# A change to a kernel

A Trainium2 kernel in Tile for eight cores. Each change is traced through the code before it is run; then its result is given, and at the end why.

## The inputs

From the reference program:

~~~python
D_MODEL = 1024
BATCH = 1
SEQ = 512
DEPTH = 2
D_MIX = D_MODEL
A_WIDTH = D_MIX // 2
B_WIDTH = D_MIX - A_WIDTH
A_HEADS = 4
A_HEAD_DIM = A_WIDTH // A_HEADS
CHUNK = 128
B_HEADS = 4
B_VAL_DIM = B_WIDTH // B_HEADS
B_KEY_DIM = B_VAL_DIM // 2
QK_WIDTH = B_HEADS * B_KEY_DIM
GATE_RANK = 16
GATE_NORMALIZER = 16.0
N_IN = 2 * A_WIDTH + 2 * QK_WIDTH + 2 * B_WIDTH + 2 * GATE_RANK
D_FF = 2816
CONV_WIDTH = 3
EPS = 1e-6
kernel_name = "hybrid_gmlp_gla_convffn_encoder"
_drawn_inputs = setup_float32
def setup_float32(seed: int = 0) -> dict:
    key = jax.random.key(0)
    ks = jax.random.split(key, 20)
    f32 = jnp.float32
    nrm = lambda k, shape, scale: jax.random.normal(k, shape, f32) * scale
    return {
        "x": nrm(ks[0], (BATCH, SEQ, D_MODEL), 1.0),
        "g_mix": 1.0 + nrm(ks[1], (DEPTH, D_MODEL), 0.02),
        "w_in": nrm(ks[2], (DEPTH, D_MODEL, N_IN), D_MODEL ** -0.5),
        "w_s": nrm(ks[3], (DEPTH, A_HEADS, CHUNK, CHUNK), CHUNK ** -0.5),
        "b_s": 1.0 + nrm(ks[4], (DEPTH, A_HEADS, CHUNK), 0.1),
        "ln_g": 1.0 + nrm(ks[5], (DEPTH, A_HEADS, A_HEAD_DIM), 0.02),
        "ln_b": nrm(ks[6], (DEPTH, A_HEADS, A_HEAD_DIM), 0.02),
        "w_gate_f": nrm(ks[7], (DEPTH, GATE_RANK, QK_WIDTH), GATE_RANK ** -0.5),
        "b_gate_f": nrm(ks[8], (DEPTH, QK_WIDTH), 0.1),
        "w_gate_b": nrm(ks[9], (DEPTH, GATE_RANK, QK_WIDTH), GATE_RANK ** -0.5),
        "b_gate_b": nrm(ks[10], (DEPTH, QK_WIDTH), 0.1),
        "g_gla": 1.0 + nrm(ks[11], (DEPTH, B_HEADS, B_VAL_DIM), 0.02),
        "w_out": nrm(ks[12], (DEPTH, D_MIX, D_MODEL), D_MIX ** -0.5),
        "g_ffn": 1.0 + nrm(ks[13], (DEPTH, D_MODEL), 0.02),
        "w_up": nrm(ks[14], (DEPTH, D_MODEL, 2 * D_FF), D_MODEL ** -0.5),
        "conv_w": nrm(ks[15], (DEPTH, CONV_WIDTH, 2 * D_FF), CONV_WIDTH ** -0.5),
        "conv_b": nrm(ks[16], (DEPTH, 2 * D_FF), 0.02),
        "w_down": nrm(ks[17], (DEPTH, D_FF, D_MODEL), D_FF ** -0.5),
        "g_final": 1.0 + nrm(ks[18], (D_MODEL,), 0.02),
    }
def setup_float32(seed=0):
    import zlib
    import numpy as np
    out = dict(_drawn_inputs(seed))
    spreads = {}
    factors = {'ln_g': 4.7,
     'ln_b': 4.745,
     'b_gate_f': 3.6,
     'b_gate_b': 3.343,
     'g_gla': 5.315,
     'g_ffn': 2.988,
     'conv_b': 3.093,
     'g_final': 2.906}
    for name, (base, spread) in spreads.items():
        noise = np.random.default_rng([zlib.crc32(name.encode()), seed]).standard_normal(out[name].shape)
        drawn = base * np.exp(spread * noise) if base else spread * noise
        out[name] = __import__('jax').numpy.asarray(drawn.astype(out[name].dtype))
    for name, factor in factors.items():
        out[name] = (out[name] * factor).astype(out[name].dtype)
    return out
def setup_inputs():
    return {k: jnp.asarray(v).astype(jnp.bfloat16) for k, v in setup_float32(0).items()}
~~~

## The kernel

This version passes the check below. Parts that the changes do not touch are left out, as marked.

~~~python
import ml_dtypes
import numpy as np
import concourse.bass as bass
from concourse import mybir
S = 512
HW_TILES = ((0, 128), (128, 128), (256, 96))
D_FF = 2816
EPS = 1e-6
ALL8 = ("core_a", "core_b", "hbm")
HEAD = ("core_a", "core_b")
LNEXP = "natural_log_exp_and_others"
GELU = "gelu_and_others"
def input_shard_spec():
    return {
        "x": (None, None, ALL8),
        "g_mix": (None, ALL8),
        "g_ffn": (None, ALL8),
        "g_final": (ALL8,),
        "w_out": (None, None, ALL8),
        "w_down": (None, None, ALL8),
        "w_s": (None, HEAD, None, None),
        "b_s": (None, HEAD, None),
# ... lines 23 to 31 left out
    bf = ml_dtypes.bfloat16
# ... lines 33 to 52 left out
def kernel(tc, ins, outs):
    nc = tc.nc
    bf = mybir.dt.bfloat16
    f32 = mybir.dt.float32
    i32 = mybir.dt.int32
    A = mybir.ActivationFunctionType
    O = mybir.AluOpType
    out = outs[0]
    PE, ACT, DVE, POOL, SP = nc.tensor, nc.scalar, nc.vector, nc.gpsimd, nc.sync
# ... lines 62 to 76 left out
    with es:
# ... lines 78 to 80 left out
        wk1 = es.enter_context(tc.sbuf_pool(name="wk1", bufs=1))
        psp = es.enter_context(tc.psum_pool(name="psp", bufs=8))
        def ps(name, dt=f32):
            if dt == f32:
                return psp.tile([128, 512], f32, name=name, tag="ps")
            return psp.tile([128, 1024], dt, name=name, tag="ps")
        E = mybir.EngineType
# ... lines 88 to 91 left out
        wz = cst.tile([128, 512], bf, name="wz")
        DVE.memset(wz[:], 0.0)
        def warm(n):
            p = ps("warm")
            for _ in range(n):
                PE.matmul(p[:], wz[:, 0:128], wz[:], start=True, stop=True)
        warm(6)
        xin = cst.tile([128, 4, 128], bf, name="xin")
        SP.dma_start(out=xin[:], in_=ins["x"][0].rearrange("(n p) c -> p n c", p=128))
        vga = cst.tile([2, 128], bf, name="vga")
        ACT.dma_start(out=vga[:], in_=ins["g_mix"][:, :])
        ident = cst.tile([128, 128], bf, name="ident")
        SP.dma_start(out=ident[:], in_=ident_d[:, :])
        wkr, wq2, wv, wva, wu, wg = [], [], [], [], [], []
        wgate, wo, wupg, wupv, wdn = [], [], [], [], []
        for l in range(2):
            wkr.append(big.tile([128, 8, 96], bf, name=f"wkr{l}"))
            wq2.append(big.tile([128, 8, 128], bf, name=f"wq2{l}"))
            wva.append(big.tile([128, 8, 128], bf, name=f"wva{l}"))
            wv.append(big.tile([128, 8, 128], bf, name=f"wv{l}"))
            wu.append(big.tile([128, 8, 128], bf, name=f"wu{l}"))
            wg.append(big.tile([128, 8, 128], bf, name=f"wg{l}"))
            wo.append(big.tile([128, 2, 4, 128], bf, name=f"wo{l}"))
            wupg.append(big.tile([128, 8, 352], bf, name=f"wupg{l}"))
            wupv.append(big.tile([128, 8, 352], bf, name=f"wupv{l}"))
            wdn.append(big.tile([128, 3, 8, 128], bf, name=f"wdn{l}"))
            t = big.tile([128, 128], bf, name=f"wgate{l}")
            wgate.append(t)
        rT = cst.tile([128, 4, 132], bf, name="rT")
        reset = cst.tile([128, 2, 130], bf, name="reset")
        win = [ins["w_in"][l].rearrange("(k p) c -> p k c", p=128) for l in range(2)]
        def after(ap, src):
            if src is not None:
                POOL.tensor_copy(ap, src)
        def load_gate(l, eng):
            eng.dma_start(out=wgate[l][64:80, 0:64], in_=ins["w_gate_f"][l])
            eng.dma_start(out=wgate[l][80:96, 64:128], in_=ins["w_gate_b"][l])
            eng.dma_start(out=wgate[l][97:98, 0:64], in_=ins["b_gate_f"][l][None, :])
            eng.dma_start(out=wgate[l][97:98, 64:128], in_=ins["b_gate_b"][l][None, :])
        def load_kr(l, src=None):
            after(wkr[l][0:1, 0, 0:1], src)
            SP.dma_start(out=wkr[l][:, :, 64:96], in_=win[l][:, :, 2560:2592])
            SP.dma_start(out=wkr[l][:, :, 0:64], in_=win[l][:, :, bass.ds(head_sp * 64 + 1280, 64)])
        def load_seg(t, l, off, src=None):
            after(t[0:1, 0, 0:1], src)
            SP.dma_start(out=t[:], in_=win[l][:, :, bass.ds(head_sp * 128 + off, 128)])
        def load_u(l, src=None):
            load_seg(wu[l], l, 0, src)
        def load_va(l, src=None):
            load_seg(wva[l], l, 512, src)
        def load_q(l, src=None):
            after(wq2[l][0:1, 0, 0:1], src)
            SP.dma_start(out=wq2[l][:, :, 0:64], in_=win[l][:, :, bass.ds(head_sp * 64 + 1024, 64)])
        def load_v(l, src=None):
            load_seg(wv[l], l, 1536, src)
        def load_g(l, src=None):
            load_seg(wg[l], l, 2048, src)
        def load_wo(l, src=None):
            after(wo[l][0:1, 0, 0, 0:1], src)
            SP.dma_start(
                out=wo[l][:], in_=ins["w_out"][l].rearrange("(a h p) c -> p a h c", a=2, h=4)
            )
        def load_up(l, src=None):
            w = ins["w_up"][l].rearrange("(k p) c -> p k c", p=128)
            after(wupg[l][0:1, 0, 0:1], src)
            SP.dma_start(out=wupg[l][:], in_=w[:, :, bass.ds(pid_sp * 352, 352)])
            SP.dma_start(out=wupv[l][:], in_=w[:, :, bass.ds(pid_sp * 352 + D_FF, 352)])
        def load_dn(l, src=None):
            d = ins["w_down"][l].rearrange("(r q) c -> q r c", r=8)
            after(wdn[l][0:1, 0, 0, 0:1], src)
            for j, (o, n) in enumerate(HW_TILES):
                SP.dma_start(out=wdn[l][0:n, j], in_=d[o : o + n])
        load_kr(0)
        load_q(0)
        ones = cst.tile([128, 128], bf, name="ones")
        DVE.memset(ones[:], 1.0)
        ones_e = cst.tile([128, 128], bf, name="ones_e")
        DVE.memset(ones_e[:], 1.0 / 128)
        eps = cst.tile([128, 1], f32, name="eps")
        DVE.memset(eps[:], EPS)
        c8 = cst.tile([8, 128], bf, name="c8")
        DVE.memset(c8[:], 1.0 / 1024)
        sgn = cst.tile([128, 2], f32, name="sgn")
# ... lines 175 to 178 left out
        xg_all = [big.tile([128, 2, 8, 256], bf, name=f"xgall{i}") for i in range(2)] * 2
        ss_all = [big.tile([8, 2, 256], bf, name=f"ssall{i}") for i in range(4)]
        mix_all = [big.tile([128, 8, 2, 256], bf, name=f"mixall{l}") for l in range(2)]
        hid_all = [big.tile([128, 8, 512], bf, name=f"hid_{j}") for j in range(2)] + [
            big.tile([128, 2, 8, 256], bf, name="hid_2")
        ]
        fin_all = xg_all[0][:].rearrange("p a r f -> p (a r f)").rearrange("p (n r c) -> p n r c", n=4, r=8)
        fss_all = big.tile([128, 2, 8, 2], f32, name="fss_all")
# ... lines 187 to 189 left out
        NSEM = 4 * 4 + 2 * 2 + 2 * 4 + 4
        cc = es.enter_context(
            tc.collective(replica_groups=[list(range(8))], shared_outs=shared, sems=NSEM)
        )
        for t in wgate:
            POOL.memset(t[64:128, :], 0.0)
            POOL.memset(t[96:97, :], 30000.0)
        POOL.memset(rT[64:96, :, 0:2], 0.0)
        POOL.memset(rT[64:96, :, 130:132], 0.0)
        POOL.memset(rT[96:98], 1.0)
        POOL.memset(rT[96:97, :, 2:130], 0.0)
        POOL.memset(reset[:], 1.0)
        POOL.memset(reset[:, :, 0:1], 0.0)
        load_gate(0, ACT)
        sem_i = [0]
        def bcast(dst, src, pattern, acquire):
            sem = cc.sems[sem_i[0]]
            sem_i[0] += 1
            inc = cc.remote_dma_broadcast_einops(dst, src, repeat=pattern, remote_sem=sem)
            cc.wait_inc(sem, inc, acquire=[acquire])
        def rsqrt(dst, src, tmp):
            ACT.activation(tmp, src, A.Ln, bias=eps[0 : src.shape[0], :])
            ACT.activation(dst, tmp, A.Exp, scale=-0.5)
        def send_x(i, add):
            ssrs = []
            sqs = []
            for hf in range(2):
                xg = wk.tile([128, 256], bf, name="xg")
                x_new = add(hf, xg)
                bcast(xg_all[i][:, hf], xg[:], "R p f -> S p R f", xg_all[i][:, hf])
                sq = wk.tile([128, 256], bf, name="sq")
                ACT.activation(sq[:], x_new[:], A.Square)
                sqs.append(sq)
            warm(2)
            for hf in range(2):
                pss = ps("pss")
                PE.matmul(pss[0:1, 0:256], ones[:, 0:1], sqs[hf][:], start=True, stop=True)
                ssr = wk.tile([1, 256], bf, name="ssr")
                DVE.tensor_copy(ssr[:], pss[0:1, 0:256])
                bcast(ss_all[i][:, hf], ssr[:], "R p f -> S (R p) f", ss_all[i][:, hf])
                warm(1 if hf == 0 else 3)
            return xg
        def add_into(xT, pxs, g):
            xTg = [wk1.tile([128, 256], f32, name=f"xTg{hf}") for hf in range(2)]
            xn = [wk.tile([128, 256], f32, name=f"xT{hf}") for hf in range(2)]
            for hf in range(2):
                POOL.tensor_scalar(xTg[hf][:], xT[hf][:], g, None, O.mult)
            def add(hf, xg):
                DVE.scalar_tensor_tensor(xg[:], pxs[hf][:, 0:256], g, xTg[hf][:], O.mult, O.add)
                DVE.tensor_tensor(xn[hf][:], pxs[hf][:, 0:256], xT[hf][:], O.add)
                return xn[hf]
            return xn, add
        def recv_rstd(i, hf, rstd):
            prs = ps("prs")
            PE.matmul(prs[:, 0:256], c8[:], ss_all[i][:, hf], start=True, stop=True)
            rln = wk.tile([128, 256], f32, name="rln")
            rsqrt(rstd[:, hf], prs[:, 0:256], rln[:])
# ... lines 247 to 251 left out
        cga = cst.tile([128, 2], f32, name="cga")
        DVE.tensor_copy(cga[:], pga[:, 0:2])
        xT = [wk.tile([128, 256], f32, name=f"xT{hf}") for hf in range(2)]
        def first(hf, xg):
            src = px0[:, hf * 256 : hf * 256 + 256]
            DVE.tensor_scalar(xg[:], src, cga[:, 0:1], None, O.mult)
            DVE.tensor_copy(xT[hf][:], src)
            return xT[hf]
        mark = send_x(0, first)
        mk = mark[0:1, 0:1]
        load_g(0, mk)
        load_u(0)
        load_va(0)
        load_v(0)
        masks = cst.tile([128, 4, 128], bf, name="masks")
        SP.dma_start(out=masks[:], in_=masks_d[:, :].rearrange("p (a i) -> p a i", a=4))
        tab = cst.tile([128, 5, 6], f32, name="tab")
# ... lines 269 to 272 left out
        ws_raw = cst.tile([128, 2, 128], bf, name="ws_raw")
        SP.dma_start(out=ws_raw[:], in_=ins["w_s"][:, 0].rearrange("l i j -> i l j"))
        bs_row = cst.tile([1, 2, 128], bf, name="bs_row")
        SP.dma_start(out=bs_row[:], in_=ins["b_s"][:, 0, :].unsqueeze(0))
        lng = cst.tile([128, 2, 128], bf, name="lng")
        SP.dma_start(out=lng[:], in_=ins["ln_g"][:, 0, :].unsqueeze(0).broadcast_to([128, 2, 128]))
        lnb = cst.tile([128, 2, 128], bf, name="lnb")
        SP.dma_start(out=lnb[:], in_=ins["ln_b"][:, 0, :].unsqueeze(0).broadcast_to([128, 2, 128]))
        vec = cst.tile([5, 128], bf, name="vec")
# ... lines 282 to 285 left out
        cw = cst.tile([8, 2, 352], bf, name="cw")
# ... lines 287 to 297 left out
        wsT = cst.tile([128, 2, 128], bf, name="wsT")
        cwT = cst.tile([128, 2, 3, 8], f32, name="cwT")
        col = cst.tile([128, 5], f32, name="col")
        ghalf = cst.tile([128, 2], f32, name="ghalf")
        def setup_ws():
            p = ps("vecT", bf)
            PE.transpose(p[:, 0:5], vec[:], ident[0:5, 0:5])
            for l in range(2):
                PE.transpose(p[:, 128 + l * 128 : 256 + l * 128], ws_raw[:, l, :], ident[:])
            DVE.tensor_copy(col[:], p[:, 0:5])
            DVE.tensor_scalar(ghalf[:], col[:, 2:4], 0.5, None, O.mult)
            DVE.tensor_copy(wsT[:], p[:, 128:384].rearrange("p (l i) -> p l i", l=2))
        cgh = cst.tile([128, 3, 2], f32, name="cgh")
        def setup_cw():
            p = ps("cwT", bf)
            for gv in range(2):
                for j, (o, n) in enumerate(HW_TILES):
                    PE.transpose(
                        p[0:n, (gv * 3 + j) * 8 : (gv * 3 + j) * 8 + 8], cw[:, gv, o : o + n], ident[0:8, 0:8]
                    )
            for gv in range(2):
                for lo, hi, n in ((0, 2, 128), (2, 3, 96)):
                    DVE.tensor_scalar(
                        cwT[0:n, gv, lo:hi, :],
                        p[0:n, (gv * 3 + lo) * 8 : (gv * 3 + hi) * 8].rearrange("p (j c) -> p j c", c=8),
                        0.5 if gv else 1.0,
                        None,
                        O.mult,
                    )
            for lo, hi, n in ((0, 2, 128), (2, 3, 96)):
                DVE.tensor_scalar(cgh[0:n, lo:hi, :], cwT[0:n, 0, lo:hi, 3:8:4], 0.5, None, O.mult)
        def gate_diag(l):
            t = wk1.tile([128, 3, 3, 128], bf, name="dg")
            for j, (o, n) in enumerate(HW_TILES):
                DVE.tensor_tensor(
                    t[0:n, j],
                    ident[0:n, :].unsqueeze(1).broadcast_to([n, 3, 128]),
                    cwT[0:n, 0, j, 4 * l : 4 * l + 3].unsqueeze(2).broadcast_to([n, 3, 128]),
                    O.mult,
                )
            return t
        for l in range(2):
            xa = xg_all[2 * l]
            pkr = ps("p_kr")
            rstd = wk1.tile([128, 2, 256], bf, name="rstd")
            rln2 = wk1.tile([128, 512], f32, name="rln2")
            for hf in range(2):
# ... lines 345 to 350 left out
                        stop=k == 7,
                    )
                if hf == 0:
                    warm(2)
                    prs = ps("prs")
                    PE.matmul(
                        prs[:], c8[:], ss_all[2 * l][:].rearrange("p a f -> p (a f)"), start=True, stop=True
                    )
                    rsqrt(rstd[:].rearrange("p a f -> p (a f)"), prs[:], rln2[:])
            hT = [big.tile([128, 8, 256], bf, name=f"hT{hf}", tag=f"h{hf}") for hf in range(2)]
            def scale_h(eng, hf, off):
                for r in range(0, 8, 4):
                    eng.tensor_tensor(
                        hT[hf][:, r : r + 4, :],
                        xa[:, bass.ds(off, 1), r : r + 4, :].rearrange("p o r f -> p (o r) f"),
                        rstd[:, bass.ds(off, 1), :].broadcast_to([128, 4, 256]),
                        O.mult,
                    )
            def proj(p, w, m, hf):
                for k in range(8):
                    PE.matmul(
                        p[0:m, hf * 256 : hf * 256 + 256], w[:, k, :], hT[hf][:, k, :], start=k == 0, stop=k == 7
                    )
            DVE.tensor_copy(wq2[l][:, :, 64:128], wq2[l][:, :, 0:64])
            la = wk1.tile([128, 4, 130], f32, name="la")
            ab = wk1.tile([128, 4, 130], f32, name="ab")
            pre = wk1.tile([128, 4, 130], f32, name="pre")
            em = wk1.tile([128, 4, 128], f32, name="em")
            ep = wk1.tile([128, 2, 128], f32, name="ep")
            kb = wk1.tile([64, 512], bf, name="kb")
            pu = ps("p_u")
            u = wk1.tile([128, 256], bf, name="u")
            va = wk1.tile([128, 2, 128], f32, name="va")
            th = wk1.tile([128, 256], f32, name="th")
            vb = wk1.tile([128, 4, 128], bf, name="vb")
            kinv = wk1.tile([128, 4, 128], bf, name="kinv")
            qdec = wk1.tile([128, 2, 128], bf, name="qdec")
            qc = wk1.tile([128, 2, 3, 128], bf, name="qc")
            def kr(dst, lo, n, off):
                DVE.tensor_tensor(
                    dst,
                    pkr[lo : lo + n].rearrange("p (a n i) -> p a n i", a=2, n=2)[:, bass.ds(off, 1)].rearrange(
                        "p o n i -> p (o n) i"
                    ),
                    rstd[lo : lo + n]
                    .rearrange("p a (n i) -> p a n i", n=2)[:, bass.ds(off, 1)]
                    .rearrange("p o n i -> p (o n) i"),
                    O.mult,
                )
            pzs = [None, None]
            def gate_z(c):
                pzs[c] = ps("p_z")
                z = pzs[c][:, 0:260].rearrange("p (n i) -> p n i", n=2)
                PE.matmul(z[0:64], wgate[l][64:98, 0:64], rT[64:98, 2 * c : 2 * c + 2, 1:131], start=True, stop=True)
                PE.matmul(z[64:128], wgate[l][64:98, 64:128], rT[64:98, 2 * c : 2 * c + 2, 0:130], start=True, stop=True)
                a = ab[:, 2 * c : 2 * c + 2, :]
                ACT.activation(a, z, A.Abs)
                ACT.activation(a, a, A.Exp, scale=-1.0)
                ACT.activation(a, a, A.Ln, bias=1.0)
                DVE.scalar_tensor_tensor(la[:, 2 * c : 2 * c + 2, :], z, 0.0, a, O.min, O.subtract)
                DVE.tensor_tensor_scan(
                    pre[:, 2 * c : 2 * c + 2, :].rearrange("p n i -> p (n i)"),
                    reset[:].rearrange("p n i -> p (n i)"),
                    la[:, 2 * c : 2 * c + 2, :].rearrange("p n i -> p (n i)"),
                    0.0,
                    O.mult,
                    O.add,
                )
            pva, pq, pv, pk, pg = ps("p_va"), ps("p_q"), ps("p_v"), ps("p_k"), ps("p_g")
            def raw(p, w):
                for k in range(8):
                    PE.matmul(
                        p[:, 0:256],
                        w[:, k, :],
                        xa[:, bass.ds(half_t, 1), k, :].rearrange("p o f -> p (o f)"),
                        start=k == 0,
                        stop=k == 7,
                    )
            def values(half):
                for n in range(2 * half, 2 * half + 2):
                    for k in range(8):
                        PE.matmul(
                            pv[:, n * 128 : (n + 1) * 128],
                            hT[half][:, k, (n % 2) * 128 : (n % 2) * 128 + 128],
                            wv[l][:, k, :],
                            start=k == 0,
                            stop=k == 7,
                        )
            raw(pq, wq2[l])
            kr(rT[64:96, 0:2, 2:130], 64, 32, half_v)
            kr(rT[64:96, 2:4, 2:130], 64, 32, oth_v)
            scale_h(DVE, 0, half_v)
            scale_h(POOL, 1, oth_p)
            for c, off in ((0, half_v), (1, oth_v)):
                kr(kb[:, c * 256 : c * 256 + 256].rearrange("p (n i) -> p n i", n=2), 0, 64, off)
            gate_z(0)
            gate_z(1)
            raw(pg, wg[l])
            proj(pu, wu[l], 128, 0)
            for n in range(2):
                for k in range(8):
                    PE.matmul(
                        pva[:, n * 128 : (n + 1) * 128],
                        hT[0][:, k, n * 128 : n * 128 + 128],
                        wva[l][:, k, :],
                        start=k == 0,
                        stop=k == 7,
                    )
            for d in range(2):
                PE.matmul(pk[d * 64 : d * 64 + 64, :], ident[0:64, 0:64], kb[:], start=True, stop=True)
            values(0)
            values(1)
            ACT.activation(ep[:], pre[:, 0:2, 1:129], A.Exp, scale=sgn[:, 0:1])
            epr = wk1.tile([128, 2, 128], f32, name="epr")
            POOL.tensor_tensor(
# ... lines 466 to 470 left out
            for c in range(2):
                ACT.activation(
                    em[:, 2 * c : 2 * c + 2], pre[:, 2 * c : 2 * c + 2, 1:129], A.Exp, scale=sgn[:, 1:2]
                )
            def inv(c):
                DVE.tensor_tensor(
                    kinv[:, 2 * c : 2 * c + 2],
                    pk[:, c * 256 : c * 256 + 256].rearrange("p (n i) -> p n i", n=2),
                    em[:, 2 * c : 2 * c + 2],
                    O.mult,
                )
            ct = wk1.tile([128, 6, 4], f32, name="ct")
            DVE.tensor_tensor(
                ct[:],
                tab[:, 0:4, :].rearrange("p t k -> p k t"),
                pre[:, :, 129:130].rearrange("p n o -> p o n").broadcast_to([128, 6, 4]),
                O.mult,
            )
            inv(0)
            cx = wk1.tile([128, 6], f32, name="cx")
            DVE.tensor_reduce(cx[:], ct[:], mybir.AxisListType.X, O.add)
            ce = wk1.tile([128, 6], f32, name="ce")
            ACT.activation(ce[:], cx[:], A.Exp, scale=1.0 / 16)
            ACT.activation(vb[:, 0:2], pv[:, 0:256].rearrange("p (n e) -> p n e", n=2), A.Copy)
            ACT.preload_act_table_set(GELU)
            inv(1)
            DVE.scalar_tensor_tensor(
                qdec[:], pq[:, 0:256].rearrange("p (n i) -> p n i", n=2), 0.125, epr[:], O.mult, O.mult
            )
            cm = wk1.tile([128, 6], f32, name="cm")
# ... lines 501 to 508 left out
            pgs = wk1.tile([128, 256], f32, name="pgs")
            DVE.tensor_tensor(
                pgs[:], pg[:, 0:256], rstd[:, bass.ds(half_v, 1), :].rearrange("p o f -> p (o f)"), O.mult
            )
            pt = ps("p_kt", bf)
            for n in range(4):
                PE.transpose(pt[:, n * 128 : (n + 1) * 128], kinv[:, n, :], ident[:])
            kt = wk1.tile([128, 4, 128], bf, name="kt")
            DVE.tensor_copy(vb[:, 2:4], pv[:, 256:512].rearrange("p (n e) -> p n e", n=2))
            DVE.tensor_copy(kt[:], pt[:, 0:512].rearrange("p (n e) -> p n e", n=4))
            pscs = []
            for d in range(2):
                psc = ps("p_s")
                for c in range(2):
                    PE.matmul(
                        psc[:, c * 128 : (c + 1) * 128],
                        kinv[d * 64 : d * 64 + 64, c, :],
                        qdec[d * 64 : d * 64 + 64, c, :],
                        start=True,
                        stop=True,
                    )
                pscs.append(psc)
            pd = ps("p_d")
            for n in range(4):
                PE.matmul(pd[:, n * 128 : (n + 1) * 128], kt[:, n, :], vb[:, n, :], start=True, stop=True)
            ds = wk1.tile([128, 4, 128], bf, name="ds")
            ACT.activation(va[:], pva[:, 0:256].rearrange("p (n e) -> p n e", n=2), A.Gelu)
            ACT.activation(ds[:], pd[:].rearrange("p (n e) -> p n e", n=4), A.Copy)
            ACT.activation(th[:], pgs[:], A.Tanh, scale=0.5)
            ACT.activation(u[:], pu[:, 0:256], A.Gelu)
            ACT.preload_act_table_set(LNEXP)
            if l == 0:
                setup_ws()
            st = wk1.tile([128, 2, 6], f32, name="st")
            mv = wk1.tile([128, 2, 2], f32, name="mv")
            var = wk1.tile([128, 2], f32, name="var")
            rs = wk1.tile([128, 2], f32, name="rs")
            nt = wk1.tile([128, 2], f32, name="nt")
            sc = wk1.tile([128, 4, 128], bf, name="sc")
            sg = wk1.tile([128, 256], f32, name="sg")
            vc = wk1.tile([128, 2, 128], f32, name="vc")
            vh = wk1.tile([128, 2, 128], bf, name="vh")
            def mask(d):
                DVE.tensor_tensor(
                    sc[:, 2 * d : 2 * d + 2, :],
                    pscs[d][:, 0:256].rearrange("p (a i) -> p a i", a=2),
                    masks[:, 2 * d : 2 * d + 2, :],
                    O.mult,
                )
            def center(n):
                DVE.scalar_tensor_tensor(
                    vc[:, n, :], va[:, n, :], mv[:, n, 0:1], lng[:, l, :], O.subtract, O.mult
                )
            mask(0)
            for n in range(2):
                DVE.bn_stats(st[:, n, :], va[:, n, :])
            for n in range(2):
                DVE.bn_aggr(mv[:, n, :], st[:, n, :])
            mask(1)
            DVE.tensor_scalar(var[:], mv[:, :, 1], EPS, None, O.add)
            center(0)
            DVE.tensor_scalar(rs[:].bitcast(i32), var[:].bitcast(i32), 1, None, O.arith_shift_right)
            center(1)
            DVE.tensor_scalar(
                rs[:].bitcast(i32), rs[:].bitcast(i32), -1.0, float(0x5F3759DF), O.mult, O.add
            )
            for _ in range(2):
                DVE.tensor_tensor(nt[:], rs[:], rs[:], O.mult)
                DVE.scalar_tensor_tensor(nt[:], nt[:], -0.5, var[:], O.mult, O.mult)
                DVE.scalar_tensor_tensor(rs[:], nt[:], 1.5, rs[:], O.add, O.mult)
            for n in range(2):
                DVE.scalar_tensor_tensor(
                    vh[:, n, :], vc[:, n, :], rs[:, n : n + 1], lnb[:, l, :], O.mult, O.add
                )
            DVE.scalar_tensor_tensor(sg[:], th[:], 1.0, pgs[:], O.add, O.mult)
            po = ps("p_o")
            for c in range(2):
                o_ = po[:, c * 128 : (c + 1) * 128]
                others = [m for m in range(4) if m != c]
                PE.matmul(o_, vb[:, c, :], sc[:, c, :], start=True, stop=False)
                PE.matmul(o_, vb[:, c, :], sc[:, 2 + c, :], start=False, stop=False)
                for x, m in enumerate(others):
                    PE.matmul(o_, ds[:, m, :], qc[:, c, x, :], start=False, stop=x == 2)
            so = wk1.tile([128, 256], bf, name="so")
            ACT.activation(so[:], po[:, 0:256], A.Square)
            pm = ps("p_m")
            for n in range(2):
                o_ = pm[:, n * 128 : (n + 1) * 128]
                PE.matmul(o_, ones[0:1, :], bs_row[:, l, :], start=True, stop=False)
                PE.matmul(o_, vh[:, n, :], wsT[:, l, :], start=False, stop=True)
            pn = ps("p_n")
            PE.matmul(pn[:, 0:256], ones_e[:], so[:], start=True, stop=True)
            mxa = wk1.tile([128, 256], bf, name="mxa")
            mxb = wk1.tile([128, 256], bf, name="mxb")
            DVE.tensor_tensor(mxa[:], pm[:, 0:256], u[:], O.mult)
            bcast(mix_all[l][:, :, 0, :], mxa[:], "R p f -> S p R f", mix_all[l][:, :, 0, :])
            ro = wk1.tile([128, 256], f32, name="ro")
            rsqrt(ro[:], pn[:, 0:256], ro[:])
            DVE.scalar_tensor_tensor(sg[:], po[:, 0:256], ghalf[:, l : l + 1], sg[:], O.mult, O.mult)
            DVE.tensor_tensor(mxb[:], ro[:], sg[:], O.mult)
            bcast(mix_all[l][:, :, 1, :], mxb[:], "R p f -> S p R f", mix_all[l][:, :, 1, :])
            if l == 0:
                setup_cw()
            dg = gate_diag(l)
            warm(6)
            pxs = [ps("p_x0"), ps("p_x1")]
            for ab_ in range(2):
                if ab_:
                    warm(2)
                for s in range(2):
                    for h in range(4):
                        PE.matmul(
                            pxs[s][:, 0:256],
                            wo[l][:, ab_, h, :],
                            mix_all[l][:, 2 * h + s, ab_, :],
                            start=ab_ == 0 and h == 0,
                            stop=ab_ == 1 and h == 3,
                        )
            xT, add = add_into(xT, pxs, col[:, l : l + 1])
            mark = send_x(2 * l + 1, add)
            if l == 0:
                load_dn(0, mark[0:1, 0:1])
# ... lines 631 to 634 left out
            rstd = wk1.tile([128, 2, 256], bf, name="rstd")
            pz0 = [ps("p_upg"), ps("p_upv")]
            def up0(hf, gv):
                for k in range(8):
                    PE.matmul(
                        pz0[gv][:, hf * 256 : hf * 256 + 256],
                        (wupg, wupv)[gv][l][:, k, 0:128],
                        xf[:, hf, k, :],
                        start=k == 0,
                        stop=k == 7,
                    )
# ... lines 646 to 650 left out
            rln2 = wk1.tile([128, 512], f32, name="rln2")
# ... lines 652 to 656 left out
            h2 = [big.tile([128, 8, 256], bf, name=f"h2{hf}", tag=f"h{hf}") for hf in range(2)]
            def scale_h2(eng, hf, r):
                eng.tensor_tensor(
                    h2[hf][:, r : r + 4, :],
                    xf[:, hf, r : r + 4, :],
                    rstd[:, hf : hf + 1, :].broadcast_to([128, 4, 256]),
                    O.mult,
                )
# ... lines 665 to 668 left out
            zr = wk1.tile([128, 512], f32, name="zr")
            DVE.tensor_tensor(zr[:], pz0[1][:], rstd_f, O.mult)
            zg0 = wk.tile([128, 512], bf, name="zg")
            DVE.tensor_tensor(zg0[:], pz0[0][:], rstd_f, O.mult)
            scale_h2(DVE, 1, 0)
            def up(j, pz, order):
                o, n = HW_TILES[j]
                for gv, hf in order:
                    for k in range(8):
                        PE.matmul(
                            pz[gv][0:n, hf * 256 : hf * 256 + 256],
                            (wupg, wupv)[gv][l][:, k, o : o + n],
                            h2[hf][:, k, :],
                            start=k == 0,
                            stop=k == 7,
                        )
            def val(j, src, a, b, z1):
                n = HW_TILES[j][1]
                c_ = cwT[0:n, 1, j, 4 * l : 4 * l + 4]
                ACT.activation(z1[0:n, a:b], src[0:n, a:b], A.Identity, scale=c_[:, 1:2], bias=c_[:, 3:4])
                lo, hi = max(a, 1), min(b, 511)
                DVE.scalar_tensor_tensor(
                    z1[0:n, lo:b], src[0:n, lo - 1 : b - 1], c_[:, 0:1], z1[0:n, lo:b], O.mult, O.add
                )
                DVE.scalar_tensor_tensor(
                    z1[0:n, a:hi], src[0:n, a + 1 : hi + 1], c_[:, 2:3], z1[0:n, a:hi], O.mult, O.add
                )
            def gate_conv(j, zg, pc, a, b):
                n = HW_TILES[j][1]
                lo, hi = max(a, 1), min(b, 511)
                PE.matmul(pc[0:n, a:b], dg[0:n, j, 1, 0:n], zg[0:n, a:b], start=True, stop=False)
                PE.matmul(pc[0:n, lo:b], dg[0:n, j, 0, 0:n], zg[0:n, lo - 1 : b - 1], start=False, stop=False)
                PE.matmul(pc[0:n, a:hi], dg[0:n, j, 2, 0:n], zg[0:n, a + 1 : hi + 1], start=False, stop=True)
            def act(j, pc, z1, a, b):
                n = HW_TILES[j][1]
                th2 = wk.tile([128, 512], f32, name="th2")
                ACT.activation(
                    th2[0:n, a:b], pc[0:n, a:b], A.Tanh, scale=0.5, bias=cgh[0:n, j, l : l + 1]
                )
                DVE.scalar_tensor_tensor(
                    z1[0:n, a:b], pc[0:n, a:b], cwT[0:n, 0, j, 4 * l + 3 : 4 * l + 4], z1[0:n, a:b], O.add, O.mult
                )
                hid = wk.tile([128, 512], bf, name=f"hid{a}")
                DVE.scalar_tensor_tensor(hid[0:n, a:b], th2[0:n, a:b], 1.0, z1[0:n, a:b], O.add, O.mult)
                dst = hid_all[2][0:n, a // 256] if j == 2 else hid_all[j][0:n]
                bcast(dst, hid[0:n, a:b], "R p f -> S p R f", dst)
                return hid
            def new_z():
                return wk.tile([128, 512], f32, name="z1")
            def copy_g(j, pz):
                n = HW_TILES[j][1]
                zg = wk.tile([128, 512], bf, name="zg")
                ACT.activation(zg[0:n], pz[0][0:n], A.Copy)
                return zg
            pz1 = [ps("p_upg"), ps("p_upv")]
            up(1, pz1, ((1, 0), (0, 0)))
            z1 = new_z()
            val(0, zr, 0, 512, z1)
            pc = ps("p_c")
            gate_conv(0, zg0, pc, 0, 512)
            act(0, pc, z1, 0, 512)
            up(1, pz1, ((1, 1), (0, 1)))
            z1 = new_z()
            val(1, pz1[1], 0, 512, z1)
            zg1 = copy_g(1, pz1)
            pz2 = [ps("p_upg"), ps("p_upv")]
            up(2, pz2, ((1, 0), (1, 1)))
            pc = ps("p_c")
            gate_conv(1, zg1, pc, 0, 512)
            up(2, pz2, ((0, 0), (0, 1)))
            act(1, pc, z1, 0, 512)
            z1 = new_z()
            val(2, pz2[1], 0, 512, z1)
            zg2 = copy_g(2, pz2)
            pcs = [ps("p_c"), ps("p_c")]
            for a in (0, 256):
                gate_conv(2, zg2, pcs[a // 256], a, a + 256)
            for a in (0, 256):
                hid = act(2, pcs[a // 256], z1, a, a + 256)
            if l == 0:
                load_q(1, hid[0:1, 511:512])
                load_va(1)
            ACT.preload_act_table_set(LNEXP)
            pfs = [ps("p_f0"), ps("p_f1")]
            for j, (o, n) in enumerate(HW_TILES):
                for hf in range(2):
                    for r in range(8):
                        rhs = hid_all[2][0:n, hf, r, :] if j == 2 else hid_all[j][0:n, r, hf * 256 : hf * 256 + 256]
                        PE.matmul(
                            pfs[hf][:, 0:256],
# ... lines 759 to 762 left out
                        )
            xT, add = add_into(xT, pfs, cga[:, 1:2] if l == 0 else col[:, 4:5])
            if l == 0:
                mark = send_x(2, add)
                load_v(1, mark[0:1, 0:1])
                load_g(1)
                load_wo(1)
                load_up(1)
                load_dn(1)
        sqs = []
        fin = [wk.tile([128, 2, 128], bf, name="fin") for hf in range(2)]
        fss = [wk.tile([128, 2], f32, name="fss") for hf in range(2)]
        for hf in range(2):
            xg = wk.tile([128, 256], bf, name="xg")
            x_new = add(hf, xg)
            sq = wk.tile([128, 256], bf, name="sq")
# ... lines 779 to 790 left out
        for hf in range(2):
            tot = wk.tile([128, 2], f32, name="tot")
            DVE.tensor_reduce(tot[:], fss_all[:, hf].rearrange("p r n -> p n r"), mybir.AxisListType.X, O.add)
            fr = wk.tile([128, 2], f32, name="fr")
# ... lines 795 to 803 left out
~~~

## The check

Each version is built for the chip and then run in the instruction-level simulator with its race detector on. The run must end, and the outputs must be finite and agree with the reference within bounds. A version can fail by a data race, a semaphore race, a deadlock, NaN or inf, wrong values, a read of memory that it has not written, or a refusal by the build. The simulator fills memory that was never written with NaN and refuses most reads of bytes that still belong to an earlier tile. Tile gives a tile its slot at its first write; tiles of one tag take their slots in the order in which the code first writes them, while other ready work may be reordered; a deadlock over slots is found when the kernel is built.

## Change 1, to the kernel above

~~~diff
--- before.py
+++ after.py
@@ -162,7 +162,6 @@
             for j, (o, n) in enumerate(HW_TILES):
                 SP.dma_start(out=wdn[l][0:n, j], in_=d[o : o + n])
         load_kr(0)
-        load_q(0)
         ones = cst.tile([128, 128], bf, name="ones")
         DVE.memset(ones[:], 1.0)
         ones_e = cst.tile([128, 128], bf, name="ones_e")
@@ -227,7 +226,7 @@
                 ssr = wk.tile([1, 256], bf, name="ssr")
                 DVE.tensor_copy(ssr[:], pss[0:1, 0:256])
                 bcast(ss_all[i][:, hf], ssr[:], "R p f -> S (R p) f", ss_all[i][:, hf])
-                warm(1 if hf == 0 else 3)
+                warm(1 if hf == 0 else (3 if i == 0 else 1))
             return xg
         def add_into(xT, pxs, g):
             xTg = [wk1.tile([128, 256], f32, name=f"xTg{hf}") for hf in range(2)]
@@ -259,7 +258,8 @@
             return xT[hf]
         mark = send_x(0, first)
         mk = mark[0:1, 0:1]
-        load_g(0, mk)
+        load_q(0, mk)
+        load_g(0)
         load_u(0)
         load_va(0)
         load_v(0)
@@ -327,10 +327,10 @@
             for lo, hi, n in ((0, 2, 128), (2, 3, 96)):
                 DVE.tensor_scalar(cgh[0:n, lo:hi, :], cwT[0:n, 0, lo:hi, 3:8:4], 0.5, None, O.mult)
         def gate_diag(l):
-            t = wk1.tile([128, 3, 3, 128], bf, name="dg")
-            for j, (o, n) in enumerate(HW_TILES):
+            t = wk1.tile([128, 2, 3, 128], bf, name="dg")
+            for i, j, n in ((0, 0, 128), (1, 2, 96)):
                 DVE.tensor_tensor(
-                    t[0:n, j],
+                    t[0:n, i],
                     ident[0:n, :].unsqueeze(1).broadcast_to([n, 3, 128]),
                     cwT[0:n, 0, j, 4 * l : 4 * l + 3].unsqueeze(2).broadcast_to([n, 3, 128]),
                     O.mult,
@@ -351,7 +351,8 @@
                         stop=k == 7,
                     )
                 if hf == 0:
-                    warm(2)
+                    if l == 0:
+                        warm(2)
                     prs = ps("prs")
                     PE.matmul(
                         prs[:], c8[:], ss_all[2 * l][:].rearrange("p a f -> p (a f)"), start=True, stop=True
@@ -372,8 +373,8 @@
                         p[0:m, hf * 256 : hf * 256 + 256], w[:, k, :], hT[hf][:, k, :], start=k == 0, stop=k == 7
                     )
             DVE.tensor_copy(wq2[l][:, :, 64:128], wq2[l][:, :, 0:64])
-            la = wk1.tile([128, 4, 130], f32, name="la")
-            ab = wk1.tile([128, 4, 130], f32, name="ab")
+            la = [wk1.tile([128, 2, 130], f32, name=f"la{c}") for c in range(2)]
+            ab = [wk1.tile([128, 2, 130], f32, name=f"ab{c}") for c in range(2)]
             pre = wk1.tile([128, 4, 130], f32, name="pre")
             em = wk1.tile([128, 4, 128], f32, name="em")
             ep = wk1.tile([128, 2, 128], f32, name="ep")
@@ -398,25 +399,33 @@
                     O.mult,
                 )
             pzs = [None, None]
-            def gate_z(c):
-                pzs[c] = ps("p_z")
-                z = pzs[c][:, 0:260].rearrange("p (n i) -> p n i", n=2)
-                PE.matmul(z[0:64], wgate[l][64:98, 0:64], rT[64:98, 2 * c : 2 * c + 2, 1:131], start=True, stop=True)
-                PE.matmul(z[64:128], wgate[l][64:98, 64:128], rT[64:98, 2 * c : 2 * c + 2, 0:130], start=True, stop=True)
-                a = ab[:, 2 * c : 2 * c + 2, :]
-                ACT.activation(a, z, A.Abs)
-                ACT.activation(a, a, A.Exp, scale=-1.0)
-                ACT.activation(a, a, A.Ln, bias=1.0)
-                DVE.scalar_tensor_tensor(la[:, 2 * c : 2 * c + 2, :], z, 0.0, a, O.min, O.subtract)
-                DVE.tensor_tensor_scan(
-                    pre[:, 2 * c : 2 * c + 2, :].rearrange("p n i -> p (n i)"),
-                    reset[:].rearrange("p n i -> p (n i)"),
-                    la[:, 2 * c : 2 * c + 2, :].rearrange("p n i -> p (n i)"),
-                    0.0,
-                    O.mult,
-                    O.add,
-                )
-            pva, pq, pv, pk, pg = ps("p_va"), ps("p_q"), ps("p_v"), ps("p_k"), ps("p_g")
+            def gate_z():
+                two = range(2)
+                zs = []
+                for c in two:
+                    z = ps("p_z")[:, 0:260].rearrange("p (n i) -> p n i", n=2)
+                    PE.matmul(z[0:64], wgate[l][64:98, 0:64], rT[64:98, 2 * c : 2 * c + 2, 1:131], start=True, stop=True)
+                    PE.matmul(z[64:128], wgate[l][64:98, 64:128], rT[64:98, 2 * c : 2 * c + 2, 0:130], start=True, stop=True)
+                    zs.append(z)
+                for c in two:
+                    ACT.activation(ab[c][:], zs[c], A.Abs)
+                for c in two:
+                    ACT.activation(ab[c][:], ab[c][:], A.Exp, scale=-1.0)
+                for c in two:
+                    ACT.activation(ab[c][:], ab[c][:], A.Ln, bias=1.0)
+                for c in two:
+                    DVE.scalar_tensor_tensor(la[c][:], zs[c], 0.0, ab[c][:], O.min, O.subtract)
+                for c in two:
+                    DVE.tensor_tensor_scan(
+                        pre[:, 2 * c : 2 * c + 2, :].rearrange("p n i -> p (n i)"),
+                        reset[:].rearrange("p n i -> p (n i)"),
+                        la[c][:].rearrange("p n i -> p (n i)"),
+                        0.0,
+                        O.mult,
+                        O.add,
+                    )
+            pva, pq, pk, pg = ps("p_va"), ps("p_q"), ps("p_k"), ps("p_g")
+            pv = []
             def raw(p, w):
                 for k in range(8):
                     PE.matmul(
@@ -427,11 +436,12 @@
                         stop=k == 7,
                     )
             def values(half):
-                for n in range(2 * half, 2 * half + 2):
+                pv.append(ps("p_v"))
+                for n in range(2):
                     for k in range(8):
                         PE.matmul(
-                            pv[:, n * 128 : (n + 1) * 128],
-                            hT[half][:, k, (n % 2) * 128 : (n % 2) * 128 + 128],
+                            pv[half][:, n * 128 : (n + 1) * 128],
+                            hT[half][:, k, n * 128 : (n + 1) * 128],
                             wv[l][:, k, :],
                             start=k == 0,
                             stop=k == 7,
@@ -443,8 +453,7 @@
             scale_h(POOL, 1, oth_p)
             for c, off in ((0, half_v), (1, oth_v)):
                 kr(kb[:, c * 256 : c * 256 + 256].rearrange("p (n i) -> p n i", n=2), 0, 64, off)
-            gate_z(0)
-            gate_z(1)
+            gate_z()
             raw(pg, wg[l])
             proj(pu, wu[l], 128, 0)
             for n in range(2):
@@ -491,7 +500,7 @@
             DVE.tensor_reduce(cx[:], ct[:], mybir.AxisListType.X, O.add)
             ce = wk1.tile([128, 6], f32, name="ce")
             ACT.activation(ce[:], cx[:], A.Exp, scale=1.0 / 16)
-            ACT.activation(vb[:, 0:2], pv[:, 0:256].rearrange("p (n e) -> p n e", n=2), A.Copy)
+            ACT.activation(vb[:, 0:2], pv[0][:, 0:256].rearrange("p (n e) -> p n e", n=2), A.Copy)
             ACT.preload_act_table_set(GELU)
             inv(1)
             DVE.scalar_tensor_tensor(
@@ -514,7 +523,6 @@
             for n in range(4):
                 PE.transpose(pt[:, n * 128 : (n + 1) * 128], kinv[:, n, :], ident[:])
             kt = wk1.tile([128, 4, 128], bf, name="kt")
-            DVE.tensor_copy(vb[:, 2:4], pv[:, 256:512].rearrange("p (n e) -> p n e", n=2))
             DVE.tensor_copy(kt[:], pt[:, 0:512].rearrange("p (n e) -> p n e", n=4))
             pscs = []
             for d in range(2):
@@ -532,13 +540,12 @@
             for n in range(4):
                 PE.matmul(pd[:, n * 128 : (n + 1) * 128], kt[:, n, :], vb[:, n, :], start=True, stop=True)
             ds = wk1.tile([128, 4, 128], bf, name="ds")
+            ACT.activation(vb[:, 2:4], pv[1][:, 0:256].rearrange("p (n e) -> p n e", n=2), A.Copy)
             ACT.activation(va[:], pva[:, 0:256].rearrange("p (n e) -> p n e", n=2), A.Gelu)
             ACT.activation(ds[:], pd[:].rearrange("p (n e) -> p n e", n=4), A.Copy)
             ACT.activation(th[:], pgs[:], A.Tanh, scale=0.5)
             ACT.activation(u[:], pu[:, 0:256], A.Gelu)
             ACT.preload_act_table_set(LNEXP)
-            if l == 0:
-                setup_ws()
             st = wk1.tile([128, 2, 6], f32, name="st")
             mv = wk1.tile([128, 2, 2], f32, name="mv")
             var = wk1.tile([128, 2], f32, name="var")
@@ -560,11 +567,11 @@
                     vc[:, n, :], va[:, n, :], mv[:, n, 0:1], lng[:, l, :], O.subtract, O.mult
                 )
             mask(0)
+            mask(1)
             for n in range(2):
                 DVE.bn_stats(st[:, n, :], va[:, n, :])
             for n in range(2):
                 DVE.bn_aggr(mv[:, n, :], st[:, n, :])
-            mask(1)
             DVE.tensor_scalar(var[:], mv[:, :, 1], EPS, None, O.add)
             center(0)
             DVE.tensor_scalar(rs[:].bitcast(i32), var[:].bitcast(i32), 1, None, O.arith_shift_right)
@@ -591,13 +598,15 @@
                     PE.matmul(o_, ds[:, m, :], qc[:, c, x, :], start=False, stop=x == 2)
             so = wk1.tile([128, 256], bf, name="so")
             ACT.activation(so[:], po[:, 0:256], A.Square)
+            if l == 0:
+                setup_ws()
+            pn = ps("p_n")
+            PE.matmul(pn[:, 0:256], ones_e[:], so[:], start=True, stop=True)
             pm = ps("p_m")
             for n in range(2):
                 o_ = pm[:, n * 128 : (n + 1) * 128]
                 PE.matmul(o_, ones[0:1, :], bs_row[:, l, :], start=True, stop=False)
                 PE.matmul(o_, vh[:, n, :], wsT[:, l, :], start=False, stop=True)
-            pn = ps("p_n")
-            PE.matmul(pn[:, 0:256], ones_e[:], so[:], start=True, stop=True)
             mxa = wk1.tile([128, 256], bf, name="mxa")
             mxb = wk1.tile([128, 256], bf, name="mxb")
             DVE.tensor_tensor(mxa[:], pm[:, 0:256], u[:], O.mult)
@@ -613,8 +622,6 @@
             warm(6)
             pxs = [ps("p_x0"), ps("p_x1")]
             for ab_ in range(2):
-                if ab_:
-                    warm(2)
                 for s in range(2):
                     for h in range(4):
                         PE.matmul(
@@ -696,18 +703,29 @@
             def gate_conv(j, zg, pc, a, b):
                 n = HW_TILES[j][1]
                 lo, hi = max(a, 1), min(b, 511)
-                PE.matmul(pc[0:n, a:b], dg[0:n, j, 1, 0:n], zg[0:n, a:b], start=True, stop=False)
-                PE.matmul(pc[0:n, lo:b], dg[0:n, j, 0, 0:n], zg[0:n, lo - 1 : b - 1], start=False, stop=False)
-                PE.matmul(pc[0:n, a:hi], dg[0:n, j, 2, 0:n], zg[0:n, a + 1 : hi + 1], start=False, stop=True)
+                PE.matmul(pc[0:n, a:b], dg[0:n, j // 2, 1, 0:n], zg[0:n, a:b], start=True, stop=False)
+                PE.matmul(pc[0:n, lo:b], dg[0:n, j // 2, 0, 0:n], zg[0:n, lo - 1 : b - 1], start=False, stop=False)
+                PE.matmul(pc[0:n, a:hi], dg[0:n, j // 2, 2, 0:n], zg[0:n, a + 1 : hi + 1], start=False, stop=True)
+            def gate_taps(j, src):
+                c_ = cwT[:, 0, j, 4 * l : 4 * l + 4]
+                zc = wk1.tile([128, 512], f32, name="zc")
+                ACT.activation(zc[:], src[:], A.Identity, scale=c_[:, 1:2], bias=c_[:, 3:4])
+                DVE.scalar_tensor_tensor(zc[:, 1:512], src[:, 0:511], c_[:, 0:1], zc[:, 1:512], O.mult, O.add)
+                DVE.scalar_tensor_tensor(zc[:, 0:511], src[:, 1:512], c_[:, 2:3], zc[:, 0:511], O.mult, O.add)
+                return zc
             def act(j, pc, z1, a, b):
                 n = HW_TILES[j][1]
                 th2 = wk.tile([128, 512], f32, name="th2")
-                ACT.activation(
-                    th2[0:n, a:b], pc[0:n, a:b], A.Tanh, scale=0.5, bias=cgh[0:n, j, l : l + 1]
-                )
-                DVE.scalar_tensor_tensor(
-                    z1[0:n, a:b], pc[0:n, a:b], cwT[0:n, 0, j, 4 * l + 3 : 4 * l + 4], z1[0:n, a:b], O.add, O.mult
-                )
+                if j == 1:
+                    ACT.activation(th2[:], pc[:], A.Tanh, scale=0.5)
+                    DVE.tensor_tensor(z1[:], pc[:], z1[:], O.mult)
+                else:
+                    ACT.activation(
+                        th2[0:n, a:b], pc[0:n, a:b], A.Tanh, scale=0.5, bias=cgh[0:n, j, l : l + 1]
+                    )
+                    DVE.scalar_tensor_tensor(
+                        z1[0:n, a:b], pc[0:n, a:b], cwT[0:n, 0, j, 4 * l + 3 : 4 * l + 4], z1[0:n, a:b], O.add, O.mult
+                    )
                 hid = wk.tile([128, 512], bf, name=f"hid{a}")
                 DVE.scalar_tensor_tensor(hid[0:n, a:b], th2[0:n, a:b], 1.0, z1[0:n, a:b], O.add, O.mult)
                 dst = hid_all[2][0:n, a // 256] if j == 2 else hid_all[j][0:n]
@@ -730,11 +748,9 @@
             up(1, pz1, ((1, 1), (0, 1)))
             z1 = new_z()
             val(1, pz1[1], 0, 512, z1)
-            zg1 = copy_g(1, pz1)
             pz2 = [ps("p_upg"), ps("p_upv")]
             up(2, pz2, ((1, 0), (1, 1)))
-            pc = ps("p_c")
-            gate_conv(1, zg1, pc, 0, 512)
+            pc = gate_taps(1, pz1[0])
             up(2, pz2, ((0, 0), (0, 1)))
             act(1, pc, z1, 0, 512)
             z1 = new_z()
~~~

### Trace

1. The hunks, in diff order.
 - `load_q(0)` moves from before `ones` to after `send_x(0, first)`, as `load_q(0, mk)`. `load_g(0)` loses its `src`. This touches `wq2[0]` and `wg[0]`.
 - The `warm` counts in `send_x`, in the norm block and in the `ab_` loop are reduced. This touches short-lived tag `ps` tiles.
 - `dg` shrinks from [128,3,3,128] to [128,2,3,128], indexed by `j // 2`.
 - `la` and `ab` become two [128,2,130] tiles each. `gate_z` handles both halves.
 - `pv` becomes two PSUM tiles, made inside `values`.
 - The copy into `vb[:, 2:4]` moves from DVE before `kt` to ACT after `ds` is declared.
 - `setup_ws()` moves after `so`. `pn` moves before `pm`. `mask(1)` moves before `bn_stats`.
 - Tile j=1's gate convolution becomes `gate_taps` into SBUF tile `zc`, with a new branch in `act`.

2. Does `wq2[0]` still have its data before its first read? `load_q(0, mk)` runs `POOL.tensor_copy(wq2[0][0:1,0,0:1], mk)` and then the SP DMA into `wq2[0][:, :, 0:64]`, which covers that seed element. `mk` is `mark[0:1, 0:1]`, an `xg` tile that `first` has written. The read `DVE.tensor_copy(wq2[l][:, :, 64:128], wq2[l][:, :, 0:64])` comes later in the code, inside the layer loop, so Tile orders it after the DMA. `load_g(0)` with `src=None` makes `after` do nothing, and its DMA fills all of `wg[0]`. Both loads hold.

3. The removed `warm` calls only write PSUM tiles that no printed line reads. Their removal takes away slot requests and no data.

4. Do the `dg` indices agree? `gate_diag` writes `t[0:n, i]` for (i,j,n) = (0,0,128) and (1,2,96). `gate_conv` reads `j // 2`: j=0 gives 0 and j=2 gives 1, on 96 partitions. It is no longer called for j=1, because that call was replaced by `gate_taps(1, pz1[0])`. Every element read has been written.

5. `gate_z`: for c=0 the matmuls read `rT[64:98, 0:2, ...]`, and for c=1 `rT[64:98, 2:4, ...]`. The two partition halves of `z` are filled, with 260 columns of fp32 inside a 512-column bank. Abs writes `ab[c]`, Exp and Ln update it in place, `la[c]` takes min(z,0) minus it, and the scan writes `pre[:, 2c:2c+2, :]`. `la[c]` and `reset` both hold 260 elements and both start at partition 0. The arithmetic matches the old form. `pzs` is left unused in the printed lines.

6. Can eight `ps` slots deadlock with one tile more? The tiles in first-write order are `pkr`, `prs`, `pq`, `z0`, `z1`, `pg`, `pu`, `pva`, `pk`, `pv[0]`, `pv[1]`. `prs` ends at the Ln of `rsqrt`. `pkr` ends after the `kr` reads, all on DVE before the `la` work. `z0` and `z1` end at the `la` instructions. When `pv[1]` needs a slot, those inputs are computable without it.
 After that `pq`, `pg`, `pu`, `pva`, `pk`, `pv[0]`, `pv[1]` are seven, and `pt` makes eight. The next tile, `psc`, can take the slot of `pk` after `inv(1)`, or of `pv[0]` after its ACT copy. Neither depends on `psc`. No cycle appears.

7. `values(half)` writes columns n*128 for n=0,1 of its own `pv[half]`, from `hT[half]` columns n*128. The old `(n % 2) * 128` gave the same columns for global chunks 2 and 3. The later readers must be `pv[0][:, 0:256]` and `pv[1][:, 0:256]`, and they are. Each 128-column group closes its accumulation before the next starts, so the `first_mm` bit clearing in the Trainium skill's "PSUM — Partial Sum Buffer" page does no harm here.

8. Who writes `vb[:, 2:4]` before its first read? `vb` is `wk1.tile([128, 4, 128], bf, name="vb")`, created per layer. The printed sequence after the change is:
 - `ACT.activation(vb[:, 0:2], pv[0][:, 0:256]..., A.Copy)`, covering chunks 0 and 1;
 - the transposes and `DVE.tensor_copy(kt[:], ...)`;
 - the two `psc` matmul groups;
 - `for n in range(4): PE.matmul(pd[:, n * 128 : (n + 1) * 128], kt[:, n, :], vb[:, n, :], ...)`;
 - `ds = wk1.tile(...)`, then `ACT.activation(vb[:, 2:4], pv[1][:, 0:256]..., A.Copy)`.
 For n=0 and n=1 the operand has a writer. For n=2 the matmul reads `vb[:, 2, :]`, and for n=3 `vb[:, 3, :]`. The only printed writer of those 256 elements per partition now stands after the loop. The removed line `DVE.tensor_copy(vb[:, 2:4], pv[:, 256:512]...)` stood before it.

9. Could the scheduler place the ACT copy before those matmuls? Tile derives dependencies from the order in which code is traced. A read followed by a write of the same bytes becomes a write-after-read edge, so the copy waits for the matmuls. Reordering therefore cannot mend it.
 Could a left-out line write the bytes? The block after `cm` is left out; its visible surroundings lead to `qc`, and the old kernel already had its own writer for `vb[:, 2:4]` in the removed line. Nothing printed supplies a second one.

10. What do the bytes hold at l=0? `wk1` has `bufs=1`, and the tag `vb` is used once per layer, so in layer 0 these bytes have no earlier `vb`. They were never written and the simulator has them as NaN. The values would enter `pd` columns 256:512, then `ds[:, 2:4]`, then `po` through `ds[:, m, :]` for m=2,3. The first event in that chain is the matmul's read of unwritten memory; the NaN is its consequence.

11. Remaining places. `setup_ws` now runs before `pm` reads `wsT` and before `ghalf` and `col` are read, so each keeps a writer ahead of its reader. The `pn` and `pm` order exchanges two independent groups. `mask(1)` needs only `pscs[1]` and `masks`.
 `gate_taps` writes the full `zc` by Identity with bias, then adds the two shifted taps, each reading one PSUM input `src` and SBUF `zc`, which is legal for VectorE. In `act`, j=1 uses `zc` with its bias already inside, so Tanh needs no `cgh` and the product needs no added bias. `zc` costs 2048 bytes per partition against 768 saved in `dg`; the total cannot be formed.

12. Weighing. The gate, value, convolution and load hunks trace clean. Step 8 is certain on every schedule and is met in layer 0, before any output. The competing label is NaN, since the fill would carry it onward; the read of never-written `vb[:, 2]` comes earlier and is the cause. The forecast is that the run stops on a read of memory that was never written.

Verdict before the run: it reads memory that it has not written, or goes out of bounds (chance of passing: 3 in 100).

### Result

The version read memory that it had not written, or went out of bounds.

~~~text
concourse.bass_interp.WorkerFailure: Worker process crashed during simulation: 1 (exit code 1), 2 (exit code 1), 3 (exit code 1), 4 (exit code 1), 5 (exit code 1), 6 (exit code 1), 7 (exit code 1), 8 (exit code 1)
Worker 1 raised RuntimeError: Attempt to read data for sbuf tensor vb_327 (id: 88) accessed memory that's uninitialized
(The other workers' errors are in this exception's `raised`, and on stderr.)
~~~

## Trying a fix

Step 8 of the trace found this fault: the message names `vb_327`, the tile `vb`, whose `vb[:, 2:4]` gets its only printed write from the ACT copy of `pv[1]`, now placed after the four `pd` matmuls that read all of `vb`. The copy has to stand before that loop.

~~~diff
--- before.py
+++ after.py
@@ -537,9 +537,9 @@
                     )
                 pscs.append(psc)
+            ACT.activation(vb[:, 2:4], pv[1][:, 0:256].rearrange("p (n e) -> p n e", n=2), A.Copy)
             pd = ps("p_d")
             for n in range(4):
                 PE.matmul(pd[:, n * 128 : (n + 1) * 128], kt[:, n, :], vb[:, n, :], start=True, stop=True)
             ds = wk1.tile([128, 4, 128], bf, name="ds")
-            ACT.activation(vb[:, 2:4], pv[1][:, 0:256].rearrange("p (n e) -> p n e", n=2), A.Copy)
             ACT.activation(va[:], pva[:, 0:256].rearrange("p (n e) -> p n e", n=2), A.Gelu)
             ACT.activation(ds[:], pd[:].rearrange("p (n e) -> p n e", n=4), A.Copy)
~~~

With the ACT copy traced ahead of the `pd` loop, chunks 2 and 3 of `vb` are written before the matmuls read them, and the copy stays on ACT with its own `pv[1]`. It needs only `values(1)`, so no slot cycle arises. The remaining risks are second faults that the first one hid. None is visible in the printed code. Chance of passing: 85 in 100.

The patched version passed the check.

The pass confirms that this late copy was the only fault the check met, so the risks in the forecast did not come about; the patched version was not run on a chip. The patch cures the fault and keeps the copy on ACT. It gives up the copy's place behind the `pd` matmuls, an order the data never allowed. The place of the removed DVE copy, just before `DVE.tensor_copy(kt[:], ...)`, would also serve.

## Why change 1 failed

The deciding rule is that unwritten memory may as a rule not be read, which comes from the check's text. Before change 1, `DVE.tensor_copy(vb[:, 2:4], ...)` stood ahead of the `pd` loop and protected these lines.

A chip would be harmed too (not run): by the code, `pd` columns 256:512 would be computed from whatever `vb[:, 2:4]` held, and `ds` and `po` would carry it on.

The trace in hindsight. Step 8 decided it, by listing the writers of `vb` in code order against the four `pd` matmuls; step 9 rightly ruled out rescue by reordering. The result bears out the tile and the kind of fault.

Two steps are inexact. Step 3 says the removal "takes away slot requests"; that holds for `warm(2)` in layer 1's norm block and in the `ab_` loop, but `send_x` still calls `warm(1)`, which takes one `ps` tile as `warm(3)` did. Step 6's list of `ps` tiles leaves out the tile of the `warm(2)` that layer 0 keeps before `prs`; nothing printed reads that tile, so the conclusion stands.

Step 9 named the left-out block after `cm` but could not read it; the failing run settles that doubt. Step 6's finding of no slot deadlock is borne out, and the space total that step 11 left open is settled, since the failing version was built and reached the simulator and the patched version passed.

To carry over. When a change moves a write that fills a tile or a part of it, list every reader of those bytes in code order and check that this write, or another write of the same bytes, still stands before the first, since Tile makes a later write wait for earlier reads.
